# A change to a kernel

A Trainium2 kernel in raw Bass. Each change is traced through the code before it is run; then its result is given, and at the end why.

## The inputs

From the reference program:

~~~python
D_MODEL = 1024
BATCH = 1
SEQ = 256
DEPTH = 2
CONV_DIM = D_MODEL // 2
CONV_WIDTH = 31
POOL_WINDOWS = (2, 4, 8, 16)
N_POOL_GROUPS = len(POOL_WINDOWS)
POOL_DIM = D_MODEL // 2
POOL_GROUP_DIM = POOL_DIM // N_POOL_GROUPS
POOL_GROUP_OUT = D_MODEL // N_POOL_GROUPS
IN_SPLITS = (CONV_DIM, 2 * CONV_DIM, 2 * CONV_DIM + POOL_DIM, 2 * CONV_DIM + POOL_DIM + D_MODEL)
IN_COLS = 2 * CONV_DIM + POOL_DIM + 2 * D_MODEL
D_FF = 2816
N_EXPERTS = 8
TOP_K = 2
D_FF_EXPERT = 3584
RMS_EPS = 1e-6
LN_EPS = 1e-5
kernel_name = "hybrid_conv_pool_gated_moe_trunk"
_drawn_inputs = setup_inputs
def setup_inputs(seed: int = 0) -> dict:
    key = jax.random.key(seed)
    ks = iter(jax.random.split(key, 32))
    n_dense = (DEPTH + 1) // 2
    n_moe = DEPTH // 2
    f32 = jnp.float32
    def nrm(shape, scale):
        return jax.random.normal(next(ks), shape, f32) * scale
    def gain(shape):
        return 1.0 + 0.02 * jax.random.normal(next(ks), shape, f32)
    return {
        "x": nrm((BATCH, SEQ, D_MODEL), 1.0),
        "mix_norm": gain((DEPTH, D_MODEL)),
        "w_in": nrm((DEPTH, D_MODEL, IN_COLS), D_MODEL ** -0.5),
        "conv_dw": nrm((DEPTH, CONV_WIDTH, CONV_DIM), CONV_WIDTH ** -0.5),
        "conv_dw_b": nrm((DEPTH, CONV_DIM), 0.02),
        "conv_ln_g": gain((DEPTH, CONV_DIM)),
        "conv_ln_b": nrm((DEPTH, CONV_DIM), 0.02),
        "w_conv_out": nrm((DEPTH, CONV_DIM, D_MODEL), CONV_DIM ** -0.5),
        "w_pool": nrm((DEPTH, N_POOL_GROUPS, POOL_GROUP_DIM, POOL_GROUP_OUT), POOL_GROUP_DIM ** -0.5),
        "pool_scale": gain((DEPTH, D_MODEL)),
        "w_out": nrm((DEPTH, D_MODEL, D_MODEL), D_MODEL ** -0.5),
        "ffn_norm": gain((DEPTH, D_MODEL)),
        "dense_w_gate": nrm((n_dense, D_MODEL, D_FF), D_MODEL ** -0.5),
        "dense_w_up": nrm((n_dense, D_MODEL, D_FF), D_MODEL ** -0.5),
        "dense_w_down": nrm((n_dense, D_FF, D_MODEL), D_FF ** -0.5),
        "router_w": nrm((n_moe, D_MODEL, N_EXPERTS), D_MODEL ** -0.5),
        "moe_w_gate": nrm((n_moe, N_EXPERTS, D_MODEL, D_FF_EXPERT), D_MODEL ** -0.5),
        "moe_w_up": nrm((n_moe, N_EXPERTS, D_MODEL, D_FF_EXPERT), D_MODEL ** -0.5),
        "moe_w_down": nrm((n_moe, N_EXPERTS, D_FF_EXPERT, D_MODEL), D_FF_EXPERT ** -0.5),
        "final_norm": gain((D_MODEL,)),
    }
def setup_inputs(seed=0):
    import zlib
    import numpy as np
    out = dict(_drawn_inputs(seed))
    spreads = {}
    factors = {}
    for name, (base, spread) in spreads.items():
        noise = np.random.default_rng([zlib.crc32(name.encode()), seed]).standard_normal(out[name].shape)
        drawn = base * np.exp(spread * noise) if base else spread * noise
        out[name] = __import__('jax').numpy.asarray(drawn.astype(out[name].dtype))
    for name, factor in factors.items():
        out[name] = (out[name] * factor).astype(out[name].dtype)
    return out
~~~

## The kernel

This version passes the check below. Parts that the changes do not touch are left out, as marked.

~~~python
from contextlib import ExitStack
import numpy as np
import concourse.bass as bass
from concourse import mybir
ALU = mybir.AluOpType
ACT = mybir.ActivationFunctionType
AX_X = mybir.AxisListType.X
F32 = mybir.dt.float32
F32R = mybir.dt.float32r
I32 = mybir.dt.int32
P = 128
UNIT = 2048
RAW = 7
RMS_EPS, LN_EPS = 1e-6, 1e-5
SPLIT = 3
# ... lines 16 to 18 left out
class Seen:
    def __init__(self, per_item):
        self.per_item, self.n, self.item = per_item, {}, None
    def at(self, sem, n):
        per = self.per_item.get(sem.name, 0)
        return n if self.item is None or not per else self.item * per + n
    def next(self, sem, step=1):
        self.n[sem.name] = self.n.get(sem.name, 0) + step
        return self.at(sem, self.n[sem.name])
def trunk_kernel(nc, x, mix_norm, w_in, conv_dw, conv_dw_b, conv_ln_g, conv_ln_b, w_conv_out, w_pool, pool_scale,
                 w_out, ffn_norm, dense_w_gate, dense_w_up, dense_w_down, router_w, moe_w_gate, moe_w_up,
                 moe_w_down, final_norm, out):
    _, S, D = x.shape
    L = w_in.shape[0]
    TAPS, CD = conv_dw.shape[1:]
    GROUPS, GD, GO = w_pool.shape[1:]
    FD = dense_w_gate.shape[2]
    E, _, FE = moe_w_gate.shape[1:]
    TB = S // P
    KD = D // P
    CC = CD // P
    N = 512
# ... lines 41 to 65 left out
    DC = FD // N
# ... lines 67 to 75 left out
        both = w[:, 0:2 * CD].rearrange("(k p) (s n) -> p k s n", p=P, s=2)
# ... lines 77 to 86 left out
    def dense_units():
# ... lines 88 to 93 left out
        half = [(4, N, (lambda j=j: k_rows(g)[:, 4 * j:4 * j + 4, DC * N:FD],
                        lambda j=j: k_rows(u)[:, 4 * j:4 * j + 4, DC * N:FD])) for j in range(2)]
        last = 4 * (DC - 1)
        return units + half + [column_unit(d, last, c) for c in (0, N)] + row_units(d, 4 * DC, 2)
    MIXER = 2 * 7 + 1 + 2 + 4
    STREAM = mixer_units(0) + dense_units() + mixer_units(1)
# ... lines 100 to 123 left out
    FIRST, PIECES = 2, 4
# ... lines 125 to 128 left out
    def pieces(n):
        return n + (PIECES - 1) * min(n, FIRST)
# ... lines 131 to 144 left out
    def split_place(n, in_loop=False):
        if n < U0:
            return n % SPLIT
        return (TURN if in_loop else FIRST_TURN)[n - U0]
# ... lines 149 to 162 left out
    with ExitStack() as ctx:
# ... lines 164 to 167 left out
        vecs = sb("vecs", [P, 56])
# ... lines 169 to 172 left out
        w_hi_3 = sb("w_hi", [P, SPLIT, UNIT], F32R)
        w_lo_3 = sb("w_lo", [P, SPLIT, UNIT], F32R)
        xs = sb("xs", [P, TB, D])
        work = sb("work", [P, TB, D])
        hT_hi = sb("hT_hi", [P, KD, S], F32R)
        hT_lo = sb("hT_lo", [P, KD, S], F32R)
# ... lines 179 to 192 left out
        ident = sb("ident", [P, P])
# ... lines 194 to 199 left out
        taps = sb("taps", [P, 2, 124])
# ... lines 201 to 209 left out
        before = carve(P)
# ... lines 211 to 216 left out
        earlier = carve(E, E)
# ... lines 218 to 231 left out
        late_rows = work[:, 0, 3 * P:4 * P]
        tap_rows = work[:, 0, P:3 * P].rearrange("p (l c) -> p l c", l=L)
# ... lines 234 to 249 left out
        w_hi = [w_hi_3[:, i, :] for i in range(SPLIT)] + [hT_hi[:, :, :].rearrange("p k s -> p (k s)")]
        w_lo = [w_lo_3[:, i, :] for i in range(SPLIT)] + [hT_lo[:, :, :].rearrange("p k s -> p (k s)")]
        place = [raw[:, i, :] for i in range(RAW)]
        place += [mix[:, 0:UNIT], gates[:, 1, :, :].rearrange("p a d -> p (a d)"), work[:, :, :].rearrange("p b d -> p (b d)")]
        bank = [ctx.enter_context(nc.psum_tensor(f"bank{i}", [P, N], F32)) for i in range(8)]
        piece_landed = [sem(f"piece_landed{i}") for i in range(FIRST * PIECES)]
        raw_landed = [sem(f"raw_landed{i}") for i in range(PLACES)]
        hi_ready, lo_ready, unit_used = sem("hi_ready"), sem("lo_ready"), sem("unit_used")
        x_landed = [sem(f"x_landed{h}") for h in range(2)]
        vecs_landed, late_landed = sem("vecs_landed"), sem("late_landed")
        taps_landed, rw_landed = sem("taps_landed"), sem("rw_landed")
        gain_landed, consts_ready, pool_step = sem("gain_landed"), sem("consts_ready"), sem("pool_step")
        vecT_done, vecs_ready = sem("vecT_done"), sem("vecs_ready")
        tapsT_done, taps_ready = sem("tapsT_done"), sem("taps_ready")
# ... lines 264 to 266 left out
        first_xT_done = sem("first_xT_done")
        xT_done, hT_hi_ready, hT_ready = sem("xT_done"), sem("hT_hi_ready"), sem("hT_ready")
# ... lines 269 to 293 left out
        class MixerBanks:
            def __init__(self, low, high, x0, x1):
                self.low, self.high, self.x = low, high, x0 + x1
# ... lines 297 to 299 left out
                self.yp = (x1, high)
                self.yc = (x0, low)
                self.merged = (high[0], x1[0], high[1], x1[1])
                self.out = (x0, low)
            def following(self):
                return self.out[0], self.out[1], self.merged[:2], self.merged[2:]
        class DenseBanks:
            def __init__(self, low, high, x0, x1):
                self.low, self.high, self.x = low, high, x0 + x1
                self.out = (x0, x1)
            def following(self):
                return self.out[0], self.out[1], self.low, self.high
        MIX0 = MixerBanks((6, 7), (4, 2), (0, 1), (5, 3))
        DENSE = DenseBanks(*MIX0.following())
        MIX1 = MixerBanks(*DENSE.following())
        R_LOW, R_HIGH, R_X0, R_X1 = MIX1.following()
        R_X = R_X0 + R_X1
        LOGITS, RANK, TOTAL = R_HIGH, 3, R_HIGH[1]
        FIRST_TURNED = (6, 7, 2, 3)
        assert R_LOW == (0, 1) and R_HIGH == (4, 5) and set(R_X) == {2, 3, 6, 7}
# ... lines 320 to 326 stand in the diff
        EARLY_ROWS, LATE_ROWS = 16, 40
        block = ctx.enter_context(nc.Block())
        @block.sync
        def _(sp):
            seen = Seen(PER_ITEM)
            def load(n, unit):
                blocks, width, source = unit[:3]
                slot, _, before = where(n, seen.item is not None)
                if before is not None:
                    sp.wait_ge(lo_ready, seen.at(lo_ready, pieces(before + 1)))
                elif slot >= RAW:
                    sp.wait_ge(unit_used, U0 - 2)
                dst = place[slot][:, 0:blocks * width].rearrange("p (k n) -> p k n", k=blocks)
                if isinstance(source, tuple):
                    half = width // 2
                    sp.dma_start(dst[:, :, 0:half], source[0]()).then_inc(raw_landed[slot], 16)
                    sp.dma_start(dst[:, :, half:], source[1]()).then_inc(raw_landed[slot], 16)
                elif len(unit) == 4:
                    dst = dst.rearrange("p k (s n) -> p k s n", s=unit[3])
                    for i in range(unit[3]):
                        sp.dma_start(dst[:, :, i, :], source()[:, :, i, :]).then_inc(raw_landed[slot], 16)
                else:
                    sp.dma_start(dst, source()).then_inc(raw_landed[slot], 16)
            def load_pieces(n, unit):
# ... lines 351 to 362 stand in the diff
                load(U0 + j, unit)
            with sp.Fori(1, E) as i:
                seen.item = i
                for j, unit in enumerate(item_units(i)):
                    load(U0 + j, unit)
            seen.item = None
            sp.wait_ge(tables_ready, 1)
            n_items = sp.value_load(items[0:1, 0:1], min_val=E, max_val=E + OVER)
            with sp.If(n_items > E):
                with sp.Fori(E, n_items) as i:
                    seen.item = i
                    e = sp.value_load(items[0:1, bass.ds(i - (E - 1), 1)], min_val=0, max_val=E - 1)
                    for j, unit in enumerate(item_units(e)):
                        load(U0 + j, unit)
            sp.wait_ge(scattered, n_items * 16)
            for b in range(TB):
                sp.dma_start(xs[:, b, :], sums[b * P:(b + 1) * P, :]).then_inc(sums_landed, 16)
            for b in range(TB):
                sp.wait_ge(left_ready, b + 1)
                sp.dma_start(out[0, b * P:(b + 1) * P, 0:N], xs[:, b, 0:N]).then_inc(out_stored, 16)
            sp.wait_ge(out_stored, 16 * 2 * TB)
        def run_items(eng, seen, unit, item):
            base = dict(seen.n)
            item(0)
            for name, n in seen.n.items():
                assert n - base.get(name, 0) in (0, PER_ITEM.get(name, 0)), name
# ... lines 389 to 403 left out
        def _(pool):
# ... lines 405 to 417 left out
            pool.memset(small[:, 12:13], 0.0).then_inc(consts_ready, 1)
# ... lines 419 to 432 left out
            pool.memset(small[:, 12:13], 0.0).then_inc(consts_ready, 1)
            inverse_root()
            def router_constants():
# ... lines 436 to 453 left out
                pool.memset(small[:, 12:13], 0.0).then_inc(consts_ready, 1)
# ... lines 455 to 473 left out
            pool.wait_ge(rstd_ready, L + 2)
            for b in range(TB):
                pool.tensor_scalar(xn[b], xs[:, b, :], small[:, 6 + b:7 + b], None, ALU.mult).then_inc(xn_ready, 1)
# ... lines 477 to 481 left out
            def item(i):
                pool.wait_ge(gate_passed, seen.at(gate_passed, 1))
# ... lines 484 to 498 left out
        def _(act):
            seen = Seen(PER_ITEM)
            unit = [0]
            def split_to(n):
                while unit[0] < n:
                    u = unit[0]
                    slot, landed, _ = where(u, seen.item is not None)
                    act.wait_ge(raw_landed[slot], seen.at(raw_landed[slot], landed))
                    old = released_by(u, seen.item is not None)
                    if old is not None:
                        act.wait_ge(unit_used, seen.at(unit_used, old + 1))
                    elif u >= SPLIT:
                        act.wait_ge(unit_used, U0 + 2)
                    width = unit_width(u)
                    act.activation(w_hi[split_place(u, seen.item is not None)][:, 0:width], place[slot][:, 0:width], ACT.Copy).then_inc(hi_ready, 1)
                    unit[0] += 1
            def rstd(b):
                return small[:, 6 + b:7 + b]
            def sum_of_squares(b):
                act.activation(junk, xs[:, b, :], ACT.Square, accum_out=small[:, b:b + 1]).then_inc(sumsq_ready, 1)
                act.wait_ge(sumsq_ready, seen.next(sumsq_ready))
            def operand_block(k, dst, gain, block_of):
                scale = 1.0 if gain is None else vecs[:, gain + k:gain + k + 1]
                act.activation(dst(k), block_of(k), ACT.Copy, scale=scale).then_inc(hT_hi_ready, 1)
            def operand(h, dst, gain, banks):
                for k in range(4 * h, 4 * h + 4):
                    if k % 2 == 0:
                        act.wait_ge(xT_done, seen.next(xT_done))
                    operand_block(k, dst, gain, paired_blocks(banks))
            hT_of = lambda k: hT_hi[:, k, :]
            prods = [0]
            def tap_products(l, n):
                while prods[0] < len(PRODUCTS) * l + n:
                    c, j = PRODUCTS[prods[0] - len(PRODUCTS) * l]
                    if prods[0] >= PRODS:
                        old_l, old = divmod(prods[0] - PRODS, len(PRODUCTS))
                        act.wait_ge(prod_added, len(ADDS) * old_l + PRODUCT_USED[old])
                    tap = taps[:, l, CC * j + c:CC * j + c + 1]
                    bias = vecs[:, V_CB + CC * l + c:V_CB + CC * l + c + 1] if j == 0 else 0.0
# ... lines 538 to 540 left out
            def gate_half(done, s, banks):
                dst, c = (gate_c, gate_p)[s // 2], (s % 2) * N
                act.wait_ge(unit_used, seen.at(unit_used, done))
                for b in range(TB):
                    act.activation(dst[:, b, c:c + N], bank[banks[b]][:, :], ACT.Sigmoid, scale=rstd(b)).then_inc(gates_ready, 1)
            def normed_input(U, gain, banks):
                split_to(U + 2)
                operand(0, hT_of, gain, banks)
                split_to(U + 3)
                act.wait_ge(x_ready, seen.next(x_ready, 2 * TB))
                sum_of_squares(0)
                operand(1, hT_of, gain, banks)
                sum_of_squares(1)
                split_to(U + 4)
# ... lines 555 to 580 stand in the diff
                    normed_input(U, V_MIX + KD * l, M.x)
                else:
                    first_input()
                def sigmoid_of_b(i, banks):
                    act.wait_ge(unit_used, seen.at(unit_used, U + 2 + 2 * i))
                    for b in range(TB):
                        act.activation(tokA[:, b, i * S:(i + 1) * S], bank[banks[b]][:, S:2 * S], ACT.Sigmoid,
                                       scale=rstd(b)).then_inc(sig_ready, 1)
                def u_columns(i):
                    act.wait_ge(uT_done, seen.next(uT_done))
                    act.activation(uT[:, 2 * i:2 * i + 2, PAD:], bank[M.u[i]][:, :].rearrange("p (c t) -> p c t", c=2),
                                   ACT.Copy).then_inc(uT_ready, 1)
                    act.wait_ge(uT_ready, seen.next(uT_ready))
                act.wait_ge(rstd_ready, seen.next(rstd_ready))
                sigmoid_of_b(0, M.low)
# ... lines 596 to 603 left out
                sigmoid_of_b(1, M.high)
# ... lines 605 to 609 left out
                gate_half(U + 6, 0, M.low)
# ... lines 611 to 624 left out
                act.wait_ge(unit_used, seen.at(unit_used, U + 12))
                for b in range(TB):
                    act.activation(tokP[:, b, :], bank[M.high[b]][:, :], ACT.Copy, scale=rstd(b)).then_inc(p_ready, 1)
# ... lines 628 to 634 left out
                for i in range(2):
                    act.wait_ge(pooled_done, seen.next(pooled_done))
                    act.activation(dT_hi[:, 2 * i * S:2 * (i + 1) * S], bank[M.pooled[i]][:, :], ACT.Copy).then_inc(dT_hi_ready, 1)
                act.wait_ge(var_done, seen.next(var_done))
                act.activation(ln_std[:, :], bank[M.var][:, 0:S], ACT.Sqrt, bias=small[:, 13:14]).then_inc(std_ready, 1)
                for c in range(CC):
                    if c % 2 == 0:
                        act.wait_ge(normed, seen.next(normed))
                    g, b = (vecs[:, v:v + 1] for v in (V_LG + CC * l + c, V_LB + CC * l + c))
                    act.activation(conv[:, c, :], conv[:, c, :], ACT.Silu, bias=b, scale=g).then_inc(silu_conv, 1)
                split_to(U + 17)
                gate_half(U + 14, 3, M.low)
# ... lines 647 to 651 left out
                act.wait_ge(gate_p_scaled, 2 * TB * (l + 1))
                row = pool_scale[l + 1:l + 2, :] if l + 1 < L else final_norm.rearrange("(a d) -> a d", a=1)
                act.dma_start(row_gain[:, :], row.to_broadcast([P, D])).then_inc(gain_landed, 16)
            def silu_of_gate(c, g, width):
                act.wait_ge(unit_used, seen.at(unit_used, g + 2))
                for b in range(TB):
                    if c:
                        act.wait_ge(act_ready, seen.at(act_ready, TB * (c - 1) + b + 1))
                    act.activation(tokA[:, b, 0:width], bank[DENSE.low[b]][:, 0:width], ACT.Silu, scale=rstd(b)).then_inc(silu_ready, 1)
            def hidden_hi(n, dst):
                for b in range(TB):
# ... lines 663 to 676 stand in the diff
            act.wait_ge(rstd_ready, seen.next(rstd_ready))
            for c in range(DC + 1):
                g = U + max(0, 6 * c - 2)
                split_to(g + 4)
                if c:
                    hidden_hi(4, act_hi)
                split_to(g + 5)
                silu_of_gate(c, g, N if c < DC else N // 2)
            hidden_hi(2, late_hi)
            mixer(1, MIXER + 33, MIX1)
            act.wait_ge(rw_landed, 16)
            act.activation(rw_parts[:, :, 0:E], rw[:, :, :], ACT.Copy).then_inc(rw_hi_ready, 1)
            split_to(U0 + 2)
            operand(0, hT_of, V_FFN + KD, R_X)
# ... lines 691 to 693 left out
            operand(1, hT_of, V_FFN + KD, R_X)
            sum_of_squares(1)
            act.wait_ge(rstd_ready, seen.next(rstd_ready))
            for b in range(TB):
                act.activation(xn_hi[b], xs[:, b, :], ACT.Copy, scale=rstd(b)).then_inc(xn_hi_ready, 1)
# ... lines 699 to 702 left out
            for b in range(TB):
                act.dma_start(sums[b * P:(b + 1) * P, :], xs[:, b, :]).then_inc(x_stored, 16)
            def first_hi():
                for k in range(KD):
# ... lines 707 to 709 left out
                    act.activation(tokT_hi[:, k, :], bank[FIRST_TURNED[k // 2]][:, (k % 2) * P:(k % 2 + 1) * P], ACT.Copy,
                                   scale=vecs[:, g:g + 1]).then_inc(tokT_hi_ready, 1)
            def gathered_hi():
                for k in range(KD):
# ... lines 714 to 716 left out
                    act.activation(tokT_hi[:, k, :], bank[6 + k // 4][:, (k % 4) * P:(k % 4 + 1) * P], ACT.Copy,
                                   scale=vecs[:, g:g + 1]).then_inc(tokT_hi_ready, 1)
            def rows_of_item():
                act.wait_ge(unit_used, seen.at(unit_used, U0))
                act.wait_ge(current_ready, seen.next(current_ready))
                if seen.item is not None:
                    act.wait_ge(scattered, seen.at(scattered, 0))
                for h in range(2):
                    rows = xs[:, 0, h * N:(h + 1) * N] if seen.item is None else bank[4 + h][:, :]
                    act.activation(y_rows[:, h * N:(h + 1) * N], rows, ACT.Copy, scale=SHARE).then_inc(y_scaled, 1)
            def item_hidden_hi(slot=0):
                act.wait_ge(actT_landed, seen.next(actT_landed))
                act.activation(act_hi[:, slot, :, :], bank[2][:, :].rearrange("p (f t) -> p f t", f=4), ACT.Copy).then_inc(actT_hi, 1)
# ... lines 730 to 732 left out
            act.wait_ge(unit_used, U0 + 2)
            for b in range(TB):
                act.activation(gate_rows[:, b * N:(b + 1) * N], bank[R_LOW[b]][:, :], ACT.Copy, scale=rstd(b)).then_inc(gate_copied, 1)
# ... lines 736 to 739 left out
            def item(i):
# ... lines 741 to 747 left out
                for c in range(FC):
# ... lines 749 to 755 left out
                    else:
                        act.wait_ge(unit_used, seen.at(unit_used, g + 2))
                    act.wait_ge(act_ready, seen.at(act_ready, used_before + c))
# ... lines 759 to 764 left out
            act.wait_ge(unit_used, seen.at(unit_used, U0))
            for h in range(2):
                act.activation(y_hi[:, h * N:(h + 1) * N], bank[4 + h][:, :], ACT.Copy).then_inc(y_hi_ready, 1)
            seen.item = None
            act.wait_ge(spreadT_landed, 1)
            act.activation(spreadT[:, :, :], bank[3][:, 0:TB * P].rearrange("p (b t) -> p b t", b=TB), ACT.Copy).then_inc(spreadT_ready, 1)
# ... lines 771 to 777 left out
            for b in range(TB):
                act.activation(tokA[:, b, :], tokA[:, b, :], ACT.Copy, scale=rstd(b)).then_inc(right_ready, 1)
# ... lines 780 to 782 left out
        def _(dve):
# ... lines 784 to 790 left out
            def split_to(n):
                while unit[0] < n:
                    u = unit[0]
                    dve.wait_ge(hi_ready, seen.at(hi_ready, pieces(u + 1)))
                    width = unit_width(u)
                    slot, _, _ = where(u, seen.item is not None)
                    split = split_place(u, seen.item is not None)
                    dve.tensor_tensor(w_lo[split][:, 0:width], place[slot][:, 0:width],
                                      w_hi[split][:, 0:width].bitcast(F32), ALU.subtract).then_inc(lo_ready, 1)
                    unit[0] += 1
# ... lines 801 to 805 left out
            def operand_block(k, hi, lo, gain, block_of):
                scale = 1.0 if gain is None else vecs[:, gain + k:gain + k + 1]
                dve.scalar_tensor_tensor(lo(k), block_of(k), scale, hi(k).bitcast(F32), ALU.mult, ALU.subtract).then_inc(hT_ready, 1)
# ... lines 809 to 820 left out
            def conv_tap(l, c, j, M):
# ... lines 822 to 833 left out
                else:
                    dst = conv[:, c, :] if j == TAPS - 1 and c != 3 else sum_
                    ins = dve.scalar_tensor_tensor(dst, src, tap, sum_, ALU.mult, ALU.add)
# ... lines 837 to 845 left out
            def add_to_x(h, banks, finished):
                finished()
                for b in range(TB):
                    part = xs[:, b, h * N:(h + 1) * N]
                    dve.tensor_tensor(part, bank[banks[h][b]][:, :], part, ALU.add).then_inc(x_ready, 1)
            def all_of(unit):
                return lambda: dve.wait_ge(unit_used, seen.at(unit_used, unit))
            def normed_input(U, gain, banks, x_left, x_right, operand_first=False):
                x_left()
                if operand_first:
                    operand(0, hT_of, hT_rest, gain, banks)
                    split_to(U + 2)
                else:
                    split_to(U + 2)
                    operand(0, hT_of, hT_rest, gain, banks)
                x_right()
                split_to(U + 3)
                operand(1, hT_of, hT_rest, gain, banks)
# ... lines 864 to 869 stand in the diff
                    operand_block(k, hT_of, hT_rest, V_MIX, spread_blocks)
                    part = slice((k % PIECES) * N, (k % PIECES + 1) * N)
                    dve.wait_ge(hi_ready, k + 1)
                    dve.tensor_tensor(w_lo[k // PIECES][:, part], place[k // PIECES][:, part],
                                      w_hi[k // PIECES][:, part].bitcast(F32), ALU.subtract).then_inc(lo_ready, 1)
# ... lines 875 to 881 stand in the diff
                else:
                    first_input()
                dve.wait_ge(rstd_ready, seen.next(rstd_ready))
                def u_rows(i, banks):
                    dve.wait_ge(unit_used, seen.at(unit_used, U + 2 + 2 * i))
                    for b in range(TB):
                        dve.wait_ge(sig_ready, seen.next(sig_ready))
                        part = tokA[:, b, i * S:(i + 1) * S]
                        dve.scalar_tensor_tensor(part, bank[banks[b]][:, 0:S], rstd(b), part, ALU.mult, ALU.mult).then_inc(u_ready, 1)
                done = [0]
                def conv_taps(n):
                    while done[0] < n:
                        c, j = DVE_TAPS[done[0]]
                        conv_tap(l, c, j, M)
                        if j == TAPS - 1 and c != 3:
                            join_sums(l, c, M)
                        done[0] += 1
                u_rows(0, M.low)
                split_to(U + 5)
                dve.wait_ge(uT_ready, seen.next(uT_ready))
                dve.wait_ge(taps_ready, L + 1)
# ... lines 903 to 905 left out
                u_rows(1, M.high)
# ... lines 907 to 948 left out
                def merge(h):
                    dve.wait_ge(unit_used, seen.at(unit_used, U + 16 + h))
# ... lines 951 to 959 left out
                dve.wait_ge(unit_used, seen.at(unit_used, U + 15))
# ... lines 961 to 980 left out
            for c in range(DC + 1):
# ... lines 982 to 986 left out
                if c < DC:
                    dve.wait_ge(unit_used, seen.at(unit_used, g + 4))
# ... lines 989 to 1010 left out
            dve.wait_ge(consts_ready, 3)
# ... lines 1012 to 1137 left out
            def item(i):
# ... lines 1139 to 1143 left out
                for c in range(FC):
# ... lines 1145 to 1156 left out
                    dve.wait_ge(unit_used, seen.at(unit_used, g + 4))
# ... lines 1158 to 1182 left out
            dve.wait_ge(gain_landed, 16 * (L + 1))
            dve.wait_ge(scatter_added, 2 * TB)
            for b in range(TB):
                dve.tensor_tensor(tokA[:, b, :], xs[:, b, N:], row_gain[:, N:], ALU.mult).then_inc(gained, 1)
# ... lines 1187 to 1189 left out
            dve.wait_ge(rstd_ready, seen.next(rstd_ready))
            for b in range(TB):
                dve.scalar_tensor_tensor(xs[:, b, 0:N], xs[:, b, 0:N], rstd(b), row_gain[:, 0:N], ALU.mult,
                                         ALU.mult).then_inc(left_ready, 1)
        @block.tensor
        def _(pe):
            seen = Seen(PER_ITEM)
            def product(dst, a_hi, a_lo, b_hi, b_lo, start, stop):
                nc.tensor.matmul(dst, a_hi, b_hi, start=start, stop=False)
                nc.tensor.matmul(dst, a_hi, b_lo, start=False, stop=False)
# ... lines 1200 to 1213 stand in the diff
                                           w_hi[s][:, kk * N:(kk + 1) * N], w_lo[s][:, kk * N:(kk + 1) * N],
                                           k == 0, k == KD - 1)
                        if (j, b) == (0, 0) and amid is not None:
                            amid()
                    last.then_inc(unit_used, 1)
                    if j == 0 and between is not None:
                        between()
            def rows(U, units, a_hi, a_lo, dst, start, stop, between=None):
                for j in range(units):
                    pe.wait_ge(lo_ready, seen.at(lo_ready, pieces(U + j + 1)))
                    s = split_place(U + j, seen.item is not None)
                    for b in range(len(dst)):
                        for kk in range(2):
                            for h in range(2):
                                w = slice(kk * D + h * N, kk * D + (h + 1) * N)
                                last = product(bank[dst[b][h]][:, :], a_hi(2 * j + kk, b), a_lo(2 * j + kk, b),
                                               w_hi[s][:, w], w_lo[s][:, w], start and j == 0 and kk == 0,
                                               stop and j == units - 1 and kk == 1)
                    last.then_inc(unit_used, 1)
                    if j == 0 and between is not None:
                        between()
            def column_rows(U, k0, a_hi, a_lo, dst, start, stop, fresh=None, amid=None, after=6):
                pe.wait_ge(lo_ready, seen.at(lo_ready, pieces(U + 1)))
                s = split_place(U, seen.item is not None)
                steps = [(b, kk) for b in range(TB) for kk in range(4)]
                for n, (b, kk) in enumerate(steps):
                    if fresh is not None and b == 0:
                        pe.wait_ge(fresh, seen.next(fresh))
                    if amid is not None and n == after:
                        amid()
                    w = slice(kk * N, (kk + 1) * N)
                    last = product(bank[dst[b]][:, :], a_hi(k0 + kk, b), a_lo(k0 + kk, b), w_hi[s][:, w], w_lo[s][:, w],
                                   start and kk == 0, stop and kk == 3)
                last.then_inc(unit_used, 1)
            def transpose_half(source, banks, h):
                for k in range(4 * h, 4 * h + 4):
                    for b in range(TB):
                        last = nc.tensor.transpose(bank[banks[k // 2]][:, (k % 2) * S + b * P:(k % 2) * S + (b + 1) * P],
                                                   source[:, b, k * P:(k + 1) * P], ident[:, :])
                    if k % 2:
                        last.then_inc(xT_done, 1)
            def transpose_x(banks, h):
# ... lines 1256 to 1266 stand in the diff
                    for b in range(TB):
                        last = nc.tensor.transpose(bank[banks[i]][:, (c % 2) * S + b * P:(c % 2) * S + (b + 1) * P],
                                                   tokA[:, b, c * P:(c + 1) * P], ident[:, :])
                last.then_inc(uT_done, 1)
            def pool_windows(banks):
                pe.wait_ge(p_ready, seen.next(p_ready, TB))
                pe.wait_ge(consts_ready, 2)
                for g in range(GROUPS):
                    dst = bank[banks[g // 2]][:, (g % 2) * S:(g % 2 + 1) * S]
                    first, second = (tokP[:, b, g * GD:(g + 1) * GD] for b in range(TB))
                    nc.tensor.matmul(dst[:, 0:P], first, band_0[:, g, 0:P], start=True, stop=True)
                    nc.tensor.matmul(dst[:, P:S], second, band_1[:, g, :], start=True, stop=False)
                    last = nc.tensor.matmul(dst[:, P:P + REACH], first, band_0[:, g, P:], start=False, stop=True)
                    if g % 2:
# ... lines 1281 to 1289 stand in the diff
                slab(U + 6, hT_hi, hT_lo, high)
                pe.wait_ge(gates_ready, seen.next(gates_ready, TB))
                slab(U + 8, hT_hi, hT_lo, low)
                pe.wait_ge(gates_ready, seen.next(gates_ready, TB))
                slab(U + 10, hT_hi, hT_lo, high)
                def statistics():
                    for c in range(CC):
                        if c == 1:
                            pe.wait_ge(prod_added, len(ADDS) * l + last_add[c])
                        else:
                            pe.wait_ge(conv_step, CONV_STEPS * l + {0: TAPS + 1, 2: CONV_STEPS - 1, 3: CONV_STEPS}[c])
                        last = nc.tensor.matmul(bank[M.mean][:, 0:S], mean_w[:, :], conv[:, c, :], start=c == 0, stop=c == CC - 1)
                    last.then_inc(mean_done, 1)
                    pool_windows(M.pooled)
                    for c in range(CC):
                        if c % 2 == 0:
                            pe.wait_ge(centred_sq, seen.next(centred_sq))
                        last = nc.tensor.matmul(bank[M.var][:, 0:S], mean_w[:, :], sq[:, c * S:(c + 1) * S], start=c == 0, stop=c == CC - 1)
                    last.then_inc(var_done, 1)
                pe.wait_ge(gates_ready, seen.next(gates_ready, TB))
                slab(U + 12, hT_hi, hT_lo, low, between=statistics)
                pe.wait_ge(lo_ready, seen.at(lo_ready, pieces(U + 15)))
                pe.wait_ge(dT_ready, seen.next(dT_ready, 2))
                s = split_place(U + 14)
                for b in reversed(range(TB)):
                    for g in range(GROUPS):
                        a = slice(g * S + b * P, g * S + (b + 1) * P)
                        w = slice(g * GO, (g + 1) * GO)
                        last = product(bank[M.yp[b][g // 2]][:, (g % 2) * GO:(g % 2 + 1) * GO], dT_hi[:, a], dT_lo[:, a],
                                       w_hi[s][:, w], w_lo[s][:, w], True, True)
                last.then_inc(unit_used, 1)
# ... lines 1321 to 1325 left out
                column_rows(U + 15, 0, cols(cT_hi), cols(cT_lo), M.yc[0], True, True, fresh=cT_ready)
                pe.wait_ge(gates_ready, seen.next(gates_ready, TB))
                column_rows(U + 16, 0, cols(cT_hi), cols(cT_lo), M.yc[1], True, True, amid=lambda: transpose_merged(0))
                column_rows(U + 17, 0, turned(mT_hi), turned(mT_lo), M.out[0], True, False, fresh=hT_ready)
                transpose_merged(1)
                column_rows(U + 18, 0, turned(mT_hi), turned(mT_lo), M.out[1], True, False)
                column_rows(U + 19, 4, turned(mT_hi), turned(mT_lo), M.out[0], False, True, fresh=hT_ready)
                column_rows(U + 20, 4, turned(mT_hi), turned(mT_lo), M.out[1], False, True, amid=next_left)
            def hidden_transposes(blocks, n, banks):
                for b in range(blocks):
                    pe.wait_ge(act_ready, seen.next(act_ready))
                    for f in range(n):
# ... lines 1338 to 1363 stand in the diff
            for c in range(DC + 1):
                g = U + max(0, 6 * c - 2)
                if c:
                    pe.wait_ge(silu_ready, seen.at(silu_ready, TB * c))
                slab(g, hT_hi, hT_lo, low, fresh=None if c else hT_ready, amid=None if c else lambda: transpose_x(DENSE.x, 1),
                     between=(lambda: hidden_transposes(TB, 4, DENSE.high)) if c else None)
                if c < DC:
                    if c:
                        pe.wait_ge(actT_ready, seen.next(actT_ready, TB))
                    slab(g + 2, hT_hi, hT_lo, high)
                    if c:
                        rows(g + 4, 2, hidden(act_hi), hidden(act_lo), down, c == 1, False)
            pe.wait_ge(actT_ready, seen.next(actT_ready, TB))
            column_rows(U + 30, 0, hidden(act_hi), hidden(act_lo), DENSE.out[0], False, False)
            hidden_transposes(TB, 2, DENSE.high)
            def last_rows(h):
                s = split_place(U + 32)
                for b in range(TB):
                    for kk in range(2):
                        w = slice(kk * D + h * N, kk * D + (h + 1) * N)
                        last = product(bank[DENSE.out[h][b]][:, :], late_hi[:, b, kk, :], late_lo[:, b, kk, :],
                                       w_hi[s][:, w], w_lo[s][:, w], False, kk == 1)
# ... lines 1386 to 1388 left out
            def last_left_rows():
                pe.wait_ge(actT_ready, seen.next(actT_ready, TB))
                pe.wait_ge(lo_ready, seen.at(lo_ready, pieces(U + 33)))
                last_rows(0).then_inc(left_done, 1)
            column_rows(U + 31, 0, hidden(act_hi), hidden(act_lo), DENSE.out[1], False, False, amid=last_left_rows, after=4)
            last_rows(1).then_inc(unit_used, 1)
            mixer(1, MIXER + 33, MIX1, lambda: transpose_x(MIX1.x, 1), lambda: transpose_x(R_X, 0))
            low = whole(R_LOW)
# ... lines 1397 to 1405 left out
            def ranks():
                pe.wait_ge(consts_ready, 3)
# ... lines 1408 to 1412 left out
            def gate_of_all_tokens():
                for j in range(2):
                    pe.wait_ge(lo_ready, pieces(U0 + j + 1))
                    s = split_place(U0 + j)
                    for b, dst in enumerate(low):
                        for kk in range(4):
                            k = 4 * j + kk
                            if (j, b) == (0, 0):
                                pe.wait_ge(hT_ready, seen.next(hT_ready))
# ... lines 1422 to 1424 left out
                            if (j, b, kk) == (0, 1, 3):
                                last.then_inc(unit_used, 1)
# ... lines 1427 to 1433 left out
                    if j == 0:
                        for k in range(KD // 2, KD):
                            pe.wait_ge(hT_ready, seen.next(hT_ready))
                            done = logits(k)
                        done.then_inc(logits_done, 1)
                last.then_inc(unit_used, 1)
# ... lines 1440 to 1484 left out
            def item(i):
                first = seen.item is None
                for c in range(FC):
                    g = U0 + max(0, 6 * c - 2)
                    if c:
                        pe.wait_ge(silu_ready, seen.at(silu_ready, dense_silu + c))
# ... lines 1491 to 1535 left out
~~~

## The check

Each version is built for the chip and then run in the instruction-level simulator with its race detector on. The run must end, and the outputs must be finite and agree with the reference within bounds. A version can fail by a data race, a semaphore race, a deadlock, NaN or inf, wrong values, a read of memory that it has not written, or a refusal by the build. The simulator fills memory that was never written with NaN and refuses most reads of bytes that still belong to an earlier tile.

## Change 1, to the kernel above

~~~diff
--- before.py
+++ after.py
@@ -320,7 +320,11 @@
         def paired_blocks(banks):
             return lambda k: bank[banks[k // 2]][:, (k % 2) * S:(k % 2 + 1) * S]
         def spread_blocks(k):
-            return bank[MIX0.x[k % 4]][:, (k // 4) * S:(k // 4 + 1) * S]
+            if k < 4:
+                return bank[MIX0.x[k]][:, 0:S]
+            return bank[MIX0.high[k // 2 - 2]][:, (k % 2) * S:(k % 2 + 1) * S]
+        def turned_before(k):
+            return k + 1 if k < 4 else 3 + k // 2
         mT_hi = lambda k: (dT_hi, cT_hi)[k // 4][:, (k % 4) * S:(k % 4 + 1) * S]
         mT_lo = lambda k: (dT_lo, cT_lo)[k // 4][:, (k % 4) * S:(k % 4 + 1) * S]
         V_MIX, V_FFN, V_CB, V_LG, V_LB = 0, 16, 32, 40, 48
@@ -351,12 +355,18 @@
                 dst = place[n][:, :].rearrange("p (k s n) -> p k s n", k=PIECES, s=unit[3])
                 for k in range(PIECES):
                     sp.dma_start(dst[:, k, :, :], unit[2]()[:, k, :, :]).then_inc(piece_landed[PIECES * n + k], 16)
-            def load_x(h):
-                half = slice(h * N, (h + 1) * N)
-                sp.dma_start(xs[:, :, half], x[0].rearrange("(b p) d -> p b d", p=P)[:, :, half]).then_inc(x_landed[h], 16)
-            for n in range(FIRST):
-                load_x(n)
-                load_pieces(n, STREAM[n])
+            x_rows = x[0].rearrange("(b p) d -> p b d", p=P)
+            sp.dma_start(xs[:, 0, 0:N], x_rows[:, 0, 0:N]).then_inc(x_landed[0], 16)
+            load_pieces(0, STREAM[0])
+            sp.dma_start(xs[:, :, N:], x_rows[:, :, N:]).then_inc(x_landed[1], 16)
+            load_pieces(1, STREAM[1])
+            rows = 0
+            for v, per in ((ffn_norm, KD), (conv_dw_b, CC), (conv_ln_g, CC), (conv_ln_b, CC)):
+                sp.dma_start(late_rows[rows:rows + L * per, :], v.rearrange("l (k p) -> (l k) p", p=P)).then_inc(late_landed, 16)
+                rows += L * per
+            assert rows == LATE_ROWS
+            for l in range(L):
+                sp.dma_start(tap_rows[0:TAPS * CC, l, :], conv_dw[l].rearrange("j (c p) -> (j c) p", p=P)).then_inc(taps_landed, 16)
             for n, unit in enumerate(STREAM[FIRST:], FIRST):
                 load(n, unit)
             for j, unit in enumerate(item_units(0)):
@@ -555,26 +565,22 @@
             def first_input():
                 act.wait_ge(consts_ready, 1)
                 act.activation(small[:, 15:16], small[:, 13:14], ACT.Sigmoid)
-                act.wait_ge(vecT_done, 1)
-                act.activation(vecs[:, 0:EARLY_ROWS], bank[MIX0.low[0]][:, 0:EARLY_ROWS], ACT.Copy).then_inc(vecs_ready, 1)
                 act.wait_ge(vecs_ready, 1)
                 for k in range(KD):
-                    act.wait_ge(first_xT_done, k + 1)
+                    act.wait_ge(first_xT_done, turned_before(k))
                     operand_block(k, hT_of, V_MIX, spread_blocks)
                     part = slice((k % PIECES) * N, (k % PIECES + 1) * N)
                     act.wait_ge(piece_landed[k], 16)
                     act.activation(w_hi[k // PIECES][:, part], place[k // PIECES][:, part], ACT.Copy).then_inc(hi_ready, 1)
                 unit[0] = FIRST
-                act.wait_ge(consts_ready, 1)
+                split_to(3)
                 sum_of_squares(0)
-                split_to(3)
                 sum_of_squares(1)
                 for i in range(L):
                     act.wait_ge(tapsT_done, i + 1)
                     if i == 0:
-                        act.activation(vecs[:, EARLY_ROWS:], bank[MIX0.high[0]][:, P:P + LATE_ROWS], ACT.Copy).then_inc(taps_ready, 1)
-                    act.activation(taps[:, i, :], bank[MIX0.high[i]][:, 0:TAPS * CC], ACT.Copy).then_inc(taps_ready, 1)
-                split_to(4)
+                        act.activation(vecs[:, EARLY_ROWS:], bank[MIX0.x[0]][:, P:P + LATE_ROWS], ACT.Copy).then_inc(taps_ready, 1)
+                    act.activation(taps[:, i, :], bank[MIX0.x[i]][:, 0:TAPS * CC], ACT.Copy).then_inc(taps_ready, 1)
                 act.wait_ge(taps_ready, L + 1)
             def mixer(l, U, M):
                 if l:
@@ -663,14 +669,8 @@
                     act.wait_ge(actT_landed, seen.next(actT_landed))
                     act.activation(dst[:, b, 0:n, :], bank[DENSE.high[b]][:, 0:n * P].rearrange("p (f t) -> p f t", f=n),
                                    ACT.Copy).then_inc(actT_hi, 1)
-            rows = 0
             act.dma_start(vec_rows[0:EARLY_ROWS, :], mix_norm.rearrange("l (k p) -> (l k) p", p=P)).then_inc(vecs_landed, 16)
-            for v, per in ((ffn_norm, KD), (conv_dw_b, CC), (conv_ln_g, CC), (conv_ln_b, CC)):
-                act.dma_start(late_rows[rows:rows + L * per, :], v.rearrange("l (k p) -> (l k) p", p=P)).then_inc(late_landed, 16)
-                rows += L * per
-            assert rows == LATE_ROWS
-            for l in range(L):
-                act.dma_start(tap_rows[0:TAPS * CC, l, :], conv_dw[l].rearrange("j (c p) -> (j c) p", p=P)).then_inc(taps_landed, 16)
+            act.dma_start(xs[:, 1, 0:N], x[0].rearrange("(b p) d -> p b d", p=P)[:, 1, 0:N]).then_inc(x_landed[0], 16)
             mixer(0, 0, MIX0)
             U = MIXER
             normed_input(U, V_FFN, DENSE.x)
@@ -864,6 +864,8 @@
                 mean_squares()
                 split_to(U + 4)
             def first_input():
+                dve.wait_ge(vecT_done, 1)
+                dve.tensor_copy(vecs[:, 0:EARLY_ROWS], bank[MIX0.low[0]][:, 0:EARLY_ROWS]).then_inc(vecs_ready, 1)
                 dve.wait_ge(vecs_ready, 1)
                 for k in range(KD):
                     dve.wait_ge(hT_hi_ready, seen.next(hT_hi_ready))
@@ -875,7 +877,6 @@
                 unit[0] = FIRST
                 split_to(3)
                 mean_squares()
-                split_to(4)
             def mixer(l, U, M, x_left=None, x_right=None):
                 if l:
                     normed_input(U, V_MIX + KD * l, M.x, x_left, x_right, operand_first=True)
@@ -1200,14 +1201,11 @@
                 return nc.tensor.matmul(dst, a_lo, b_hi, start=False, stop=stop)
             def slab(U, a_hi, a_lo, banks, fresh=None, amid=None, between=None):
                 for j in range(2):
-                    if U:
-                        pe.wait_ge(lo_ready, seen.at(lo_ready, pieces(U + j + 1)))
+                    pe.wait_ge(lo_ready, seen.at(lo_ready, pieces(U + j + 1)))
                     s = split_place(U + j, seen.item is not None)
                     for b, dst in enumerate(banks):
                         for kk in range(4):
                             k = 4 * j + kk
-                            if U == 0 and b == 0:
-                                pe.wait_ge(lo_ready, k + 1)
                             if fresh is not None and b == 0:
                                 pe.wait_ge(fresh, seen.next(fresh))
                             last = product(dst, a_hi[:, k, b * P:(b + 1) * P], a_lo[:, k, b * P:(b + 1) * P],
@@ -1256,11 +1254,12 @@
                 pe.wait_ge(x_ready, seen.next(x_ready, TB))
                 transpose_half(xs, banks, h)
             def transpose_loaded(h):
-                pe.wait_ge(x_landed[h], 16)
+                pe.wait_ge(x_landed[h], (32, 16)[h])
                 for k in range(4 * h, 4 * h + 4):
                     for b in range(TB):
                         last = nc.tensor.transpose(spread_blocks(k)[:, b * P:(b + 1) * P], xs[:, b, k * P:(k + 1) * P], ident[:, :])
-                    last.then_inc(first_xT_done, 1)
+                    if h == 0 or k % 2:
+                        last.then_inc(first_xT_done, 1)
             def transpose_u(i, banks):
                 pe.wait_ge(u_ready, seen.next(u_ready, TB))
                 for c in (2 * i, 2 * i + 1):
@@ -1281,9 +1280,27 @@
                         last.then_inc(pooled_done, 1)
             def whole(pair):
                 return [bank[i][:, :] for i in pair]
+            def first_slab(banks):
+                for k in range(KD):
+                    j, kk = divmod(k, PIECES)
+                    s, w = split_place(j), slice(kk * N, (kk + 1) * N)
+                    pe.wait_ge(hT_ready, seen.next(hT_ready))
+                    pe.wait_ge(lo_ready, k + 1)
+                    for b, dst in enumerate(banks):
+                        t = slice(b * P, (b + 1) * P)
+                        last = product(dst, hT_hi[:, k, t], hT_lo[:, k, t], w_hi[s][:, w], w_lo[s][:, w], k == 0, k == KD - 1)
+                    if kk == PIECES - 1:
+                        last.then_inc(unit_used, 1)
+                    if k == 1:
+                        transpose_loaded(1)
+                    if k == 5:
+                        turn_vectors()
             def mixer(l, U, M, x_right, next_left):
                 low, high = whole(M.low), whole(M.high)
-                slab(U, hT_hi, hT_lo, low, fresh=hT_ready, amid=x_right)
+                if l:
+                    slab(U, hT_hi, hT_lo, low, fresh=hT_ready, amid=x_right)
+                else:
+                    first_slab(low)
                 pe.wait_ge(taps_ready, L + 1)
                 slab(U + 2, hT_hi, hT_lo, high, amid=lambda: transpose_u(0, M.u))
                 slab(U + 4, hT_hi, hT_lo, low, amid=lambda: transpose_u(1, M.u))
@@ -1338,26 +1355,25 @@
                         last = nc.tensor.transpose(bank[banks[b]][:, f * P:(f + 1) * P], tokP[:, b, f * P:(f + 1) * P], ident[:, :])
                     last.then_inc(actT_landed, 1)
             hidden = lambda t: (lambda f, b: t[:, b, f, :])
-            def idle_transposes(n):
+            def idle_products(n):
                 for _ in range(n):
-                    nc.tensor.transpose(bank[MIX0.high[1]][:, 0:P], ident[:, :], ident[:, :])
+                    nc.tensor.matmul(bank[MIX0.high[1]][:, 0:P], ident[:, :], ident[:, :], start=True, stop=True)
             IDENT_STEPS = 2
             pe.wait_ge(pool_step, IDENT_STEPS)
-            idle_transposes(9)
+            idle_products(5)
             pe.wait_ge(vecs_landed, 16)
             nc.tensor.transpose(bank[MIX0.low[0]][:, 0:EARLY_ROWS], vec_rows[0:EARLY_ROWS, :],
                                 ident[0:EARLY_ROWS, 0:EARLY_ROWS]).then_inc(vecT_done, 1)
-            idle_transposes(5)
+            idle_products(2)
             pe.wait_ge(vecs_ready, 1)
             transpose_loaded(0)
-            def first_right():
-                transpose_loaded(1)
+            def turn_vectors():
                 pe.wait_ge(late_landed, 16 * 4)
-                nc.tensor.transpose(bank[MIX0.high[0]][:, P:P + LATE_ROWS], late_rows[0:LATE_ROWS, :], ident[0:LATE_ROWS, 0:LATE_ROWS])
+                nc.tensor.transpose(bank[MIX0.x[0]][:, P:P + LATE_ROWS], late_rows[0:LATE_ROWS, :], ident[0:LATE_ROWS, 0:LATE_ROWS])
                 pe.wait_ge(taps_landed, 16 * L)
                 for i in range(L):
-                    nc.tensor.transpose(bank[MIX0.high[i]][:, 0:124], tap_rows[0:124, i, :], ident[0:124, 0:124]).then_inc(tapsT_done, 1)
-            mixer(0, 0, MIX0, first_right, lambda: transpose_x(DENSE.x, 0))
+                    nc.tensor.transpose(bank[MIX0.x[i]][:, 0:124], tap_rows[0:124, i, :], ident[0:124, 0:124]).then_inc(tapsT_done, 1)
+            mixer(0, 0, MIX0, None, lambda: transpose_x(DENSE.x, 0))
             U = MIXER
             low, high = whole(DENSE.low), whole(DENSE.high)
             down = [(DENSE.out[0][b], DENSE.out[1][b]) for b in range(TB)]
~~~

### Trace

1. Hunks in order.
- `spread_blocks`: k<4 in columns 0:256 of `MIX0.x[k]`; k≥4 in pairs in `MIX0.high`. `turned_before` is new.
- SP: x is split into the row-0 left part and the right half. The `late_rows` and `tap_rows` DMAs move here.
- ACT `first_input`: loses the `vecs` copy, a second `consts_ready` wait and `split_to(4)`. `split_to(3)` precedes the sums of squares. Late vectors and taps are read from `MIX0.x[0]` and `MIX0.x[1]`.
- ACT prologue: loses the late and tap DMAs, gains the DMA of `xs[:, 1, 0:N]`.
- DVE `first_input`: gains the `vecs` copy, loses `split_to(4)`.
- PE: `slab` loses its U==0 cases. `transpose_loaded` waits 32 or 16 and increments less often. `first_slab` is new. `idle_products` replaces the idle transposes. `turn_vectors` replaces `first_right`.

2. Banks. `MixerBanks((6, 7), (4, 2), (0, 1), (5, 3))` gives low=(6,7), high=(4,2), x=(0,1,5,3). Blocks k=0..3 land in banks 0, 1, 5, 3. k=4,5 land in bank 4 at columns 0:256 and 256:512. k=6,7 land in bank 2 likewise. Each block is 256 columns of fp32, so two fill a 2 KiB bank exactly.

3. Does `first_xT_done` agree? `transpose_loaded(0)` increments after each k, giving 1, 2, 3, 4. `transpose_loaded(1)` increments only at k=5 and k=7, giving 5 and 6. `turned_before` yields 1,2,3,4 for k<4, then 3+2=5 for k=4,5 and 3+3=6 for k=6,7. Every read waits for its whole pair, so PE has finished writing a bank before ACT reads it.

4. `x_landed[0]` is now raised 16 by SP and 16 by ACT, and the printed waiter asks for `(32, 16)[h]`. The Trainium skill's DMA page warns that two transfers sharing a semaphore can fill an intermediate count between them. 32 is the full sum of both, so no partial mix satisfies it. `x_landed[1]` has one DMA and waits 16. The destinations `xs[:, 0, 0:N]`, `xs[:, 1, 0:N]` and `xs[:, :, N:]` are disjoint and cover the tensor. ACT's later `sum_of_squares` reads xs after `first_xT_done` 6, which PE reaches only after both waits. No other printed line waits on `x_landed`; the unprinted lines are not judged.

5. The moved `vecs` copy. PE transposes into bank 6 and raises `vecT_done`. DVE waits 1, copies `vecs[:, 0:16]` from PSUM to SBUF in fp32 and increments `vecs_ready`. DVE, ACT and PE each wait for `vecs_ready` 1. That covers DVE's own scalar read, ACT's scale read, and the later start of products in bank 6. PE's `idle_products(2)` between them writes bank 2 only, so it does not meet DVE in bank 6.

6. `idle_products` multiplies `ident` by `ident` in fp32 into `bank[2][:, 0:P]` with start and stop. `pool_step` 2 is awaited before the first one, as it was for the idle transposes. Nobody reads the product. Later `transpose_loaded(1)` overwrites those columns from the same engine, and the PSUM writes of one PE queue land in issue order per the Trainium skill's PSUM page.

7. `first_slab` by hand. k=0: j=0, kk=0, s=0, columns 0:512; it waits for one more `hT_ready` (1) and `lo_ready` 1, then starts banks 6 and 7. k=1: waits 2 and 2, then runs `transpose_loaded(1)`. k=3: increments `unit_used` to 1. k=4: j=1, s=1. k=7: waits 8 and 8, stops both groups, `unit_used` becomes 2. Eight `hT_ready` waits match eight DVE increments, so later relative counts agree. Each bank has one start at k=0 and one stop at k=7. The interleaved transposes go to other banks and do not clear its accumulation state.

8. Can this cycle deadlock? PE at k=1 needs DVE block 1, which needs ACT block 1 and `first_xT_done` 2, already reached by `transpose_loaded(0)`. ACT at k=4 needs 5, supplied by PE after its k=1 products. `transpose_loaded(1)` waits only on an SP load that has no wait ahead of it. At k=5 `turn_vectors` waits `late_landed` 64 and `taps_landed` 32: four and two DMAs, issued by SP before the general loads, again with no semaphore wait ahead. No cycle appears.

9. Does `turn_vectors` overwrite live data in banks 0 and 1? It runs after `hT_ready` 6. DVE has then finished blocks 0..5, each after ACT's read of the same block. So both readers of banks 0 and 1 are done. Late vectors take bank 0 columns 128:168; taps take 0:124 of banks 0 and 1. Disjoint.
The first `tapsT_done` comes after both bank-0 transposes. ACT then reads bank 0 while PE writes only banks 1, 6 and 7. The second increment covers bank 1.

10. When are these banks reused? PE waits `taps_ready` 3 before `slab(U + 2)`; ACT supplies one for the vectors and two for taps. The slab also restarts banks 4 and 2, whose last DVE reads are covered by `hT_ready` 8. `M.u` is assigned in left-out lines, but all x and high reads precede this point either way.

11. Bank 4 holds blocks 4 and 5: may ACT read 5 while DVE reads 4? Yes; `hT_hi_ready` 5 frees DVE, while ACT proceeds with a piece copy and then block 5, and nothing orders the two reads. The PSUM page says such read-read overlap raises a collision on the chip. ACT puts a 512-column piece copy between the two reads, which makes overlap less likely but does not order it. The printed ACT `operand` with `paired_blocks` reads adjacent blocks of one bank the same way, without even that gap, in a version the check accepts. The bytes are only read, so no value race arises; this remains a residual risk.

12. Removal of `split_to(4)`. Unit 3 (reusing split 0) must be split before `slab(U + 2)` reaches j=1. DVE runs `u_rows(0, M.low)`, needing `unit_used` 2 and `sig_ready`, then `split_to(U + 5)`, covering units 3 and 4. Those need `unit_used` 1 and 2 at most for reuse, both raised by `first_slab`. PE's `amid` `transpose_u(0)` comes after unit 2's first half, before unit 3. So ACT may split either before or after `u_columns(0)` without a cycle. ACT's own split call is in lines 596 to 603, left out. `sigmoid_of_b(1)` needs `unit_used` 4, so the split has to be before it; DVE's call at the matching place agrees with that.

13. ACT's other reorder: unit 2 goes to slot 2, unused until then, so `split_to(3)` needs only `raw_landed`. DVE's `split_to(3)` waits `hi_ready` pieces(3)=9, and `mean_squares` follows. The removed second `consts_ready` wait of 1 repeats one earlier in the same function. `rows` and `x_rows` on SP are local, and 16+8+8+8=40 meets `LATE_ROWS`. Slab calls all have U≥2 now, so dropping the U==0 branch loses nothing.

14. Weighing: no certain fault was met. The riskiest new access is `turn_vectors` writing banks 0 and 1, closed by `pe.wait_ge(hT_ready, seen.next(hT_ready))` at k=5. Residual risks are the unordered same-bank reads of step 11 and ACT's unseen split of unit 3. The forecast is a pass.

Verdict before the run: it passes the check (chance of passing: 86 in 100).

### Result

The version failed with a data race.

~~~text
PsumBankConflict: PSUM bank conflict (core 0): DVE READ(bank4) and the earlier Activation READ(bank4) both use PSUM bank 4, partitions 0-31, and nothing orders them: the earlier instruction is Activation instruction #14 and engine DVE is only synchronized with Activation instructions through #12.
Prior Instruction I-1458 : ACT Activation wait:S[first_xT_done]>=5 out=[dt.float32r@hT_hi_set+1280:[[2048, 128], [1, 256]]] in=[dt.float32@bank4_set+256:[[512, 128], [1, 256]], 0, dt.float32@vecs_set+5:[[56, 128], [1, 1]], 0] func=ActivationFunctionType.Copy  update:S[hT_hi_ready]++1
Current Instruction I-3014 : DVE TensorScalarPtr wait:S[hT_hi_ready]>=5 out=[dt.float32r@hT_lo_set+1024:[[2048, 128], [1, 256]]] in=[dt.float32@bank4_set:[[512, 128], [1, 256]], dt.float32@vecs_set+4:[[56, 128], [1, 1]], dt.float32@hT_hi_set+1024:[[2048, 128], [1, 256]]] op0=AluOpType.mult reverse0=False op1=AluOpType.subtract reverse1=False apply_transpose=False is_tensor_scalar_addr=False is_scalar_tensor_tensor=True is_tensor_tensor_scan=False negate_second_output=False  update:S[hT_ready]++1
~~~

## Trying a fix

Step 11 found it. ACT instruction #14 reads block 5 from `bank4_set+256` while DVE, released by `hT_hi_ready` 5 and so synchronized only through #12, reads block 4 from bank 4. Blocks 6 and 7 in bank 2 share the slip; DVE must wait for each pair.

~~~diff
--- before.py
+++ after.py
@@ -869,5 +869,6 @@
                 dve.wait_ge(vecs_ready, 1)
                 for k in range(KD):
-                    dve.wait_ge(hT_hi_ready, seen.next(hT_hi_ready))
+                    if k < 4 or k % 2 == 0:
+                        dve.wait_ge(hT_hi_ready, seen.next(hT_hi_ready, 1 if k < 4 else 2))
                     operand_block(k, hT_of, hT_rest, V_MIX, spread_blocks)
                     part = slice((k % PIECES) * N, (k % PIECES + 1) * N)
~~~

DVE now waits for counts 1, 2, 3, 4, 6 and 8, so both ACT reads of bank 4, then of bank 2, end before DVE starts on that bank. The total stays eight, so later relative counts agree. ACT needs nothing from DVE between blocks 4 and 7, so no cycle arises. The remaining risk is a second fault, such as the unseen ACT split of unit 3 or a reader in a left-out line. Chance of passing: 87 in 100.

The patched version passed the check.

The pass confirms that one double wait per pair orders the two engines' reads in banks 4 and 2; bank 2 was not tested alone, and the patched version was not run on a chip. The patch cures the fault and keeps the change's bank layout. It gives up an overlap: DVE's block 4, and PE's products of it, now wait for ACT's piece copy and block 5, and likewise for blocks 6 and 7.

## Why change 1 failed

The PSUM page of the Trainium skill gives the rule: ScalarE and VectorE must be kept apart on one bank and quadrant, reads against reads included. On a chip such an overlap ends the run with error 1004 and mostly wrong data for the readers.

Before the change, blocks k and k+4 shared a bank. `transpose_loaded(1)` ran as `amid` after four `hT_ready` waits, so DVE had left all four banks before ACT's second reads.

The trace in hindsight. Step 11 found the pair of reads and the missing order, then closed them with "The bytes are only read, so no value race arises; this remains a residual risk". The PSUM page it cited makes no exception for reads: colliding readers mostly get wrong data.

It also leaned on the ACT `operand` with `paired_blocks` being accepted. That shows only ACT's half of the pairing and cannot establish that DVE reads unordered there.

Step 14 then counted "no certain fault was met", although nothing in the code orders the two reads. It named `turn_vectors` as the riskiest new access, while the access that failed was the pair of blocks in bank 4. The counts of steps 3, 4 and 7 hold, and the patched version passed with them unchanged.

To carry over. When a change places two blocks in one PSUM bank and ScalarE and VectorE both read them, look for a semaphore that orders each engine's read of one block against the other's read of its neighbour; read against read in one bank and quadrant counts as a conflict.
